# Gated two-branch convolution layer with feed-forward network and final norm

A Trainium2 kernel in Tile, and a series of changes to it. Each change is traced through the code, then its result is given.

The kernel runs one layer over 256 prompt and 64 sample tokens, with the 2048 features held as 16 chunks of 128 partitions. Weight pieces are loaded by DMA into `raw` tiles, ScalarE and VectorE split them into high and low F32R parts, and TensorE adds three products per block into one of six `acc` PSUM banks. Post functions then gate, convolve, normalise and add the accumulators, and `hilo` splits the next operand. In `run_rows` the last 256 output features are finished with tokens on partitions, in two prompt blocks and one sample block, and the class `Out` normalises and stores them with the other 14 chunks. The framework derives semaphores and slots from tile accesses, while `tc.issue_after` and the chain in `dve` fix the order on single engines.

## The inputs

The reference program's inputs, by name, type and shape:

~~~text
x_prompt: float32 [1, 256, 2048]
x_sample: float32 [8, 8, 2048]
state_conv_a: float32 [1, 8, 2, 2048]
state_conv_b: float32 [1, 8, 30, 2048]
norm_mix_g: float32 [1, 2048]
w_in: float32 [1, 2048, 14336]
conv_a_w: float32 [1, 3, 2048]
w_out_a: float32 [1, 2048, 2048]
conv_b_w: float32 [1, 31, 2048]
conv_b_bias: float32 [1, 2048]
ln_b_g: float32 [1, 2048]
ln_b_b: float32 [1, 2048]
w_out_b: float32 [1, 2048, 2048]
w_o: float32 [1, 2048, 2048]
norm_ffn_g: float32 [1, 2048]
w_gate: float32 [1, 2048, 5632]
w_up: float32 [1, 2048, 5632]
w_down: float32 [1, 5632, 2048]
final_norm_g: float32 [2048]
~~~

## The kernel

This version passes the check below. Parts that the changes do not touch are left out, as marked.

~~~python
from contextlib import ExitStack
import concourse.bass as bass
import concourse.tile as tile
from concourse import mybir
from concourse.masks import make_identity
from concourse._compat import with_exitstack
F32 = mybir.dt.float32
F32R = mybir.dt.float32r
I32 = mybir.dt.int32
AF = mybir.ActivationFunctionType
ALU = mybir.AluOpType
PSUM = bass.MemoryType.PSUM
P = 128
D = 2048
NC = D // P
T = 320
TP = 256
SB, SS = 8, 8
TS = SB * SS
WA, WB = 3, 31
DFF = 5632
NF = DFF // P
RMS_EPS = 1e-6
LN_EPS = 1e-5
KP = 4
KE = 6
NB = 256
RAW_BUFS = 5
SPL_BUFS = 3
SLOTS = 100
DMA_AHEAD = 4
SPL_AHEAD = 2
@with_exitstack
def trunk_kernel(ctx: ExitStack, tc: tile.TileContext, a):
    nc = tc.nc
    ve, ac, te = nc.vector, nc.scalar, nc.tensor
    const = ctx.enter_context(tc.tile_pool(name="const", bufs=1))
    io = ctx.enter_context(tc.tile_pool(name="io", bufs=1))
    wp = ctx.enter_context(tc.tile_pool(name="wp", bufs=SPL_BUFS))
    cp = ctx.enter_context(tc.tile_pool(name="cp", bufs=SLOTS))
    sm = ctx.enter_context(tc.tile_pool(name="sm", bufs=1))
    ps_acc = ctx.enter_context(tc.tile_pool(name="ps_acc", bufs=6, space=PSUM))
    ps_t = ctx.enter_context(tc.tile_pool(name="ps_t", bufs=2, space=PSUM))
    uid = [0]
    def nm(s):
        uid[0] += 1
        return f"{s}_{uid[0]}"
    def slot(s, dt=F32, shape=(P, T)):
        return cp.tile(list(shape), dt, tag="c", name=nm(s))
    def pst(s, shape=(P, 512)):
        return ps_t.tile(list(shape), F32, tag="t", name=nm(s))
    HT = T // 2
    blk = [(0, P), (HT, P), (P, TS)]
    def alt(t):
        return t.rearrange("p (a b) -> p b a", a=2)
    def seq2(t):
        return t.rearrange("p (b a) -> p b a", a=2)
    def smp(t):
        return t.rearrange("p (a b) -> p a b", a=2)[:, :, P:HT]
    def two(t):
        return t.rearrange("p (a b) -> p a b", a=2)
    HD = D // 2
    Q = 32
# ... lines 64 to 66 left out
    W = T + 3 * NB
    lead = const.tile([P, NC + T], F32, name="lead")
    opening = io.tile([P, 2 * D], F32, tag="pair", name="opening")
    xone = io.tile([P, D], F32, tag="one", name="xone")
# ... lines 71 to 84 left out
    def load_x(c, n=1):
        if c < 10:
            o = xone[:, (c - 4) * T : (c + n - 4) * T]
            for i in range(n):
                xc[c + i] = o[:, i * T : (i + 1) * T]
        else:
            o = xc[c] = slot("xc")
        sp.dma_start(out=o, in_=a["xs"][:, c * T : (c + n) * T])
# ... lines 93 to 98 left out
    ident = const.tile([P, P], F32, name="ident")
    make_identity(nc, ident)
    ones = const.tile([P, P], F32, name="ones")
    nc.gpsimd.memset(ones, 1.0)
    warm = const.tile([P, 1], F32, name="warm")
    prm = const.tile([P, 5 * P], F32, name="prm")
    def load_params():
        with tc.issue_after(last_load[0].ins):
            nc.sync.dma_start(out=prm[:, 0:624], in_=a["prm"])
    def col(i):
        return prm[:, i : i + 1]
# ... lines 110 to 119 left out
    def unit(w, n0, k0, nk, acts, post, nj=2):
        u = {"post": post, "acts": acts, "nk": nk, "nj": nj, "pieces": []}
        for k in range(0, nk, KP):
            q = {"w": w, "n0": n0, "k0": k0 + k, "ka": k, "n": min(KP, nk - k), "nb": nj * P}
            u["pieces"].append(len(pieces))
            pieces.append(q)
        units.append(u)
    def group(specs):
        us = []
        for w, n0, acts, post in specs:
            us.append({"post": post, "acts": acts, "nk": NC, "nj": 2, "pieces": []})
            units.append(us[-1])
        for k in range(0, NC, KP):
            for u, (w, n0, _, _) in zip(us, specs):
                u["pieces"].append(len(pieces))
                pieces.append({"w": w, "n0": n0, "k0": k, "ka": k, "n": KP, "nb": NB})
        return us
# ... lines 137 to 140 left out
    def load_part(i, k, k1, eng):
        q = pieces[i]
        if "raw" not in q:
            q["raw"] = wp.tile([P, KP, NB], F32, tag="raw", bufs=RAW_BUFS, name=nm("raw"))
        last_load[0] = eng.dma_start(
            out=q["raw"][:, k:k1, :], in_=q["w"][q["n0"] // NB, :, q["k0"] + k : q["k0"] + k1, :]
        )
        return last_load[0].ins
    def load_to(i):
        while nload[0] <= min(i, len(pieces) - 1):
            load_part(nload[0], 0, pieces[nload[0]]["n"], sp)
            if nload[0] in after_load:
                after_load[nload[0]]()
            nload[0] += 1
    def split_to(i):
        while nsplit[0] <= min(i, len(pieces) - 1):
# ... lines 157 to 170 left out
            h = wp.tile([P, KP, NB], F32R, tag="whi", name=nm("whi"))
            l = wp.tile([P, KP, NB], F32R, tag="wlo", name=nm("wlo"))
# ... lines 173 to 177 left out
    def split(q, k0, k1):
        last_split["ac"] = hi_part(q, k0, k1)
        last_split["ve"] = lo_part(q, k0, k1)
    def hi_part(q, k0, k1):
        ks = slice(k0, k1)
        return ac.copy(out=q["hi"][:, ks, :], in_=q["raw"][:, ks, :]).ins
    def lo_part(q, k0, k1):
        ks = slice(k0, k1)
        return ve.tensor_tensor(
            out=q["lo"][:, ks, :], in0=q["raw"][:, ks, :], in1=q["hi"][:, ks, :].bitcast(F32), op=ALU.subtract
        ).ins
    late = []
    def flush_late():
        for f in late:
            f()
        late.clear()
    bg = []
    credit = [0.0]
    def pump(us):
        credit[0] = min(credit[0], 0.0) + us
        while bg and credit[0] > 0:
            c, f = bg.pop(0)
            f()
            credit[0] -= c
    def drain():
        pump(1e9)
        credit[0] = 0.0
    def begin(u):
        acc = [ps_acc.tile([P, 512], F32, tag="acc", name=nm("acc")) for _ in range(u["nj"])]
# ... lines 207 to 209 left out
        def prod(q, k, j, which=None):
            kk = q["ka"] + k
            wh = q["hi"][:, k, j * P : (j + 1) * P]
            wl = q["lo"][:, k, j * P : (j + 1) * P]
            o = acc[j][:, :T]
            if which in (None, 0):
                last = te.matmul(o, wh, hi_(kk), start=(kk == 0), stop=False)
            if which in (None, 1):
                last = te.matmul(o, wh, lo_(kk), start=False, stop=False)
            if which in (None, 2):
                last = te.matmul(o, wl, hi_(kk), start=False, stop=(kk == nk - 1))
            return last.ins
# ... lines 222 to 277 left out
    def hilo(val, s, halved=False):
        ho, vi = (lambda t: t, lambda t: t) if halved else (alt, seq2)
        h = slot(s + "h", F32R)
        l = slot(s + "l", F32R)
        ac.copy(out=ho(h), in_=vi(val))
        ve.tensor_tensor(out=ho(l), in0=vi(val), in1=ho(h.bitcast(F32)), op=ALU.subtract)
        return h, l
    def rsqrt(v, y, t, shape):
        s = tuple(slice(0, x) for x in shape)
        vv, yy, tt = v[s], y[s], t[s]
        ve.tensor_scalar(out=tt.bitcast(I32), in0=vv.bitcast(I32), scalar1=1, scalar2=None, op0=ALU.logical_shift_right)
        ve.tensor_scalar(
            out=yy.bitcast(I32), in0=tt.bitcast(I32), scalar1=-1.0, scalar2=float(0x5F3759DF), op0=ALU.mult, op1=ALU.add
        )
        for _ in range(3):
            ve.tensor_tensor(out=tt, in0=yy, in1=vv, op=ALU.mult)
            ve.scalar_tensor_tensor(out=tt, in0=tt, scalar=-0.5, in1=yy, op0=ALU.mult, op1=ALU.mult)
            ve.scalar_tensor_tensor(out=yy, in0=tt, scalar=1.5, in1=yy, op0=ALU.add, op1=ALU.mult)
    NQ = T // Q
    stat = sm.tile([P, 6 * NQ], F32, name="stat")
    def sc(i):
        return stat[:, i * NQ : (i + 1) * NQ]
    def token_sums(v):
        ft = slot("ft")
        ve.transpose(out=ft, in_=v)
        ve.tensor_reduce(
            out=sc(0), in_=ft.rearrange("p (b t) -> p b t", t=Q), op=ALU.add, axis=mybir.AxisListType.X
        )
        for n in (2 * Q, Q):
            for p0 in range(0, P, 2 * n):
                ve.tensor_copy(out=sc(1)[p0 : p0 + n], in_=sc(0)[p0 + n : p0 + 2 * n])
                ve.tensor_copy(out=sc(1)[p0 + n : p0 + 2 * n], in_=sc(0)[p0 : p0 + n])
            ve.tensor_tensor(out=sc(0), in0=sc(0), in1=sc(1), op=ALU.add)
        return sc(0)
    def over_partitions(out, v):
        ft = slot("ft")
        ve.tensor_copy(out=ft.rearrange("p (b t) -> p b t", t=Q), in_=v.unsqueeze(2).broadcast_to((P, NQ, Q)))
        ve.transpose(out=out, in_=ft)
    def token_rsqrt(v, eps):
        tot = token_sums(v)
        ve.tensor_scalar(out=sc(2), in0=tot, scalar1=1.0 / D, scalar2=eps, op0=ALU.mult, op1=ALU.add)
        rsqrt(sc(2), sc(3), sc(4), (P, NQ))
        return sc(3)
    def csum(dst, src, c):
        if c == 0:
            return ve.tensor_copy(out=dst, in_=src).ins
        return ve.tensor_tensor(out=dst, in0=dst, in1=src, op=ALU.add).ins
    rst = sm.tile([P, 3], F32, name="rst")
    rtmp = sm.tile([P, 3], F32, name="rtmp")
    rb = sm.tile([P, T], F32, name="rb")
    lnacc = sm.tile([P, T], F32, name="lnacc")
    lnr = sm.tile([P, T], F32, name="lnr")
# ... lines 330 to 332 left out
    def x_chunk(c):
        r_hi[c] = slot("rh", F32R)
        r_lo[c] = slot("rl", F32R)
        if c < 2:
            x_last["ve"] = ve.tensor_scalar(out=r_hi[c], in0=xc[c], scalar1=g_mix(c), scalar2=None, op0=ALU.mult).ins
        else:
            x_last["ac"] = ac.activation(out=r_hi[c], in_=xc[c], func=AF.Copy, scale=g_mix(c)).ins
        x_last["ve"] = ve.scalar_tensor_tensor(
            out=r_lo[c], in0=xc[c], scalar=g_mix(c), in1=r_hi[c].bitcast(F32), op0=ALU.mult, op1=ALU.subtract
        ).ins
    def x_square(c):
        q = slot("sq")
        x_last["ac"] = ac.activation(out=q, in_=xc[c], func=AF.Square).ins
        x_last["ve"] = csum(lnacc, q, c)
    rbh = []
    def x_factor():
        tot = token_sums(lnacc)
        v, r, y, t = sc(2), sc(3), sc(4), sc(5)
        ve.tensor_scalar(out=v, in0=tot, scalar1=1.0 / D, scalar2=RMS_EPS, op0=ALU.mult, op1=ALU.add)
        ac.activation(out=r, in_=v, func=AF.Sqrt)
        ac.activation(out=warm, in_=r[:, 0:1], func=AF.Sigmoid)
        ve.reciprocal(out=y, in_=r)
        ve.tensor_tensor(out=t, in0=v, in1=y, op=ALU.mult)
# ... lines 356 to 360 left out
    def x_norm(c):
        hr = slot("hr")
        ve.scalar_tensor_tensor(out=hr, in0=xc[c], scalar=g_mix(c), in1=rbh[0], op0=ALU.mult, op1=ALU.mult)
        h_hi[c], h_lo[c] = hilo(hr, "h", True)
# ... lines 365 to 368 left out
    def load_states(b):
        for c in (2 * b, 2 * b + 1):
            ex[c] = slot("ext", shape=(P, SB, WB - 1))
            with tc.issue_after(last_load[0].ins):
                nc.sync.dma_start(out=ex[c], in_=a["sb"][c])
    def states_through():
        with tc.issue_after(last_load[0].ins):
            nc.sync.dma_start(out=a["nb_old"], in_=a["state_conv_b"][0, :, SS : WB - 1, :])
    w_in = a["w_in"]
    O_B, O_C, O_V, O_GA, O_GB, O_SA, O_SB = (i * D for i in range(7))
    cb = [None] * NC
    sg = {}
    def conv_b_tasks(c, up):
        tasks = []
        win = []
        def first():
            if win_[0] is None:
                win_[0] = io.tile([P, 2, D], F32, tag="pair", name=nm("win"))
# ... lines 387 to 390 left out
            for i in range(5):
                g0 = 4 - i
                g1 = T // SS if i == 4 else TP // SS
                last = ac.copy(out=w[:, g0:g1, 8 * i : 8 * i + 8], in_=ub[:, 0 : g1 - g0, :]).ins
            with tc.issue_after(last):
                ac.copy(out=w[:, TP // SS :, 2:32], in_=ex[c])
            cb[c] = slot("cb")
            ac.activation(out=cb[c], in_=up, func=AF.Identity, scale=w_cb(WB - 1, c), bias=b_cb(c))
        def tap(j):
            o = cb[c].rearrange("p (g t) -> p g t", t=SS)
            ve.scalar_tensor_tensor(out=o, in0=win[0][:, :, j + 2 : j + 10], scalar=w_cb(j, c), in1=o, op0=ALU.mult, op1=ALU.add)
# ... lines 402 to 406 left out
    def post_gb(b, raw):
        def f(acc):
# ... lines 409 to 412 left out
            for j in range(2):
                s = slot("sg")
                if raw:
                    ve.tensor_tensor(out=s, in0=acc[j][:, :T], in1=rb, op=ALU.mult)
                    ac.activation(out=s, in_=s, func=AF.Sigmoid)
                else:
                    ac.activation(out=s, in_=acc[j][:, :T], func=AF.Sigmoid)
                sg[2 * b + j] = s
        return f
    def post_ga(b, raw):
        def f(acc):
            for j in range(2):
                c = 2 * b + j
                up = slot("up")
                ve.tensor_tensor(out=up, in0=acc[j][:, :T], in1=sg.pop(c), op=ALU.mult)
                if raw:
                    ve.tensor_tensor(out=up, in0=up, in1=rb, op=ALU.mult)
                nc.sync.dma_start(out=a["nb_new"][c], in_=up[:, TP - (WB - 1) : T])
                bg.extend(conv_b_tasks(c, up))
        return f
# ... lines 433 to 437 left out
    SR = SB * (WA - 1)
    def load_state_a():
        sta[0] = slot("sta", shape=(P, NC * SR))
        with tc.issue_after(last_load[0].ins):
            nc.sync.dma_start(out=sta[0], in_=a["sa"])
    def post_c(b):
        def f(acc):
            for j in range(2):
                s = slot("cs")
                ac.copy(out=s, in_=acc[j][:, :T])
                csb[2 * b + j] = s
        return f
    def post_v(b):
        def f(acc):
            for j in range(2):
                c = 2 * b + j
                cvp = slot("cvp")
                cve = slot("cve", shape=(P, SB, WA - 1 + SS))
                ac.copy(out=cve[:, :, 0 : WA - 1], in_=sta[0][:, c * SR : (c + 1) * SR].rearrange("p (b j) -> p b j", b=SB))
                ve.tensor_tensor(out=cvp, in0=acc[j][:, :T], in1=csb.pop(c), op=ALU.mult)
                ac.copy(out=cve[:, :, WA - 1 :], in_=cvp[:, TP:T].rearrange("p (b t) -> p b t", b=SB))
                if c == 0:
                    cvl[0] = slot("cvl", shape=(P, NC, 2 * (SB + 1)))
                ac.copy(
                    out=cvl[0][:, c].rearrange("p (i t) -> p i t", t=2),
                    in_=cvp[:, TP - SS : T].rearrange("p (i t) -> p i t", t=SS)[:, :, SS - 2 :],
                )
                if c == NC - 1:
                    nc.sync.dma_start(out=a["na"], in_=cvl[0])
                o = slot("ca")
                os_ = o[:, TP:T].rearrange("p (b t) -> p b t", b=SB)
                ac.activation(out=o, in_=cvp, func=AF.Copy, scale=w_ca(2, c))
                for t in (1, 0):
                    s_ = WA - 1 - t
# ... lines 472 to 476 left out
    def post_b(b):
        def f(acc):
            for j in range(2):
                c = 2 * b + j
                v = slot("av")
                ve.tensor_tensor(out=v, in0=acc[j][:, :T], in1=cva.pop(c), op=ALU.mult)
                a_hi[c], a_lo[c] = hilo(v, "a")
        return f
    mu = rb
    z_hi, z_lo = [None] * NC, [None] * NC
    def ln_tasks():
        tasks = []
        def mean():
            ve.tensor_scalar(out=sc(2), in0=token_sums(lnacc), scalar1=1.0 / D, scalar2=None, op0=ALU.mult)
        tasks.append((1.6, mean))
        tasks.append((0.9, lambda: over_partitions(mu, sc(2))))
        def center(c):
            with tc.issue_after(last_split["ve"]):
                ve.tensor_tensor(out=cb[c], in0=cb[c], in1=mu, op=ALU.subtract)
            q = slot("sq")
            ac.activation(out=q, in_=cb[c], func=AF.Square)
            csum(lnacc, q, c)
        for c in range(NC):
            tasks.append((0.8, lambda c=c: center(c)))
        tasks.append((2.4, lambda: token_rsqrt(lnacc, LN_EPS)))
        tasks.append((0.9, lambda: over_partitions(lnr, sc(3))))
        def norm(c):
            z = cb[c]
            with tc.issue_after(last_split["ve"]):
                ve.tensor_tensor(out=z, in0=z, in1=lnr, op=ALU.mult)
            s = slot("sz")
            ac.activation(out=s, in_=z, func=AF.Sigmoid, scale=g_ln(c), bias=b_ln(c))
            ve.tensor_scalar(out=z, in0=z, scalar1=g_ln(c), scalar2=b_ln(c), op0=ALU.mult, op1=ALU.add)
            ve.tensor_tensor(out=z, in0=z, in1=s, op=ALU.mult)
# ... lines 511 to 513 left out
    def zsplit(c):
        z_hi[c], z_lo[c] = hilo(cb[c], "z")
# ... lines 516 to 518 left out
    def post_gate(b):
        def f(acc):
            for j in range(2):
                s = slot("gt")
                ac.activation(out=s, in_=acc[j][:, :T], func=AF.Sigmoid)
                gts[2 * b + j] = s
        return f
    def post_ya(b):
        def f(acc):
            for j in range(2):
                c = 2 * b + j
                m_a[c] = slot("ma")
                ve.tensor_tensor(out=m_a[c], in0=acc[j][:, :T], in1=gts.pop(c), op=ALU.mult)
        return f
    def post_yb(b):
        def f(acc):
            for j in range(2):
                c = 2 * b + j
                t = slot("mt")
                ve.tensor_tensor(out=t, in0=acc[j][:, :T], in1=gts.pop(c), op=ALU.mult)
                ve.tensor_tensor(out=t, in0=t, in1=m_a[c], op=ALU.add)
                m_hi[c], m_lo[c] = hilo(t, "m")
        return f
    x2 = [None] * NC
    g_hi, g_lo = [None] * NC, [None] * NC
    facc, rf = lnacc, lnr
    def post_o(b):
        def f(acc):
            for j in range(2):
                c = 2 * b + j
                xr = slot("xr")
                nc.sync.dma_start(out=xr, in_=a["x"][:, c * T : (c + 1) * T])
                x2[c] = slot("x2")
                ve.tensor_tensor(out=x2[c], in0=acc[j][:, :T], in1=xr, op=ALU.add)
                h = slot("gh", F32R)
                l = slot("gl", F32R)
                ac.activation(out=alt(h), in_=seq2(x2[c]), func=AF.Copy, scale=g_ffn(c))
                ve.scalar_tensor_tensor(
                    out=alt(l), in0=seq2(x2[c]), scalar=g_ffn(c), in1=alt(h.bitcast(F32)), op0=ALU.mult, op1=ALU.subtract
                )
                g_hi[c], g_lo[c] = h, l
                q = slot("sq")
                ac.activation(out=q, in_=x2[c], func=AF.Square)
                csum(facc, q, c)
        return f
    def ffn_stat():
        over_partitions(rf, token_rsqrt(facc, RMS_EPS))
    f_hi, f_lo = [None] * NF, [None] * NF
    fp = {}
    def post_g(f0):
        def f(acc):
            for j in range(2):
                t = slot("ft")
                s = slot("fs")
                ve.tensor_tensor(out=t, in0=acc[j][:, :T], in1=rf, op=ALU.mult)
                ac.activation(out=s, in_=t, func=AF.Sigmoid)
                ve.tensor_tensor(out=t, in0=t, in1=s, op=ALU.mult)
                ve.tensor_tensor(out=t, in0=t, in1=rf, op=ALU.mult)
                fp[f0 + j] = t
        return f
    def post_u(f0):
        def f(acc):
            for j in range(2):
                t = fp.pop(f0 + j)
                ve.tensor_tensor(out=t, in0=acc[j][:, :T], in1=t, op=ALU.mult)
                f_hi[f0 + j], f_lo[f0 + j] = hilo(t, "f")
        return f
    def post_d1(b):
        def f(acc):
            for j in range(2):
                c = 2 * b + j
                o = x2[c]
                if c < CT:
                    ve.tensor_tensor(out=o, in0=acc[j][:, :T], in1=o, op=ALU.add)
                else:
                    x2[c] = slot("x3")
                    ve.tensor_tensor(out=alt(x2[c]), in0=seq2(acc[j][:, :T]), in1=seq2(o), op=ALU.add)
        return f
    xgt = []
    def xg(c, t0=0, n=T):
        t, k = (xgt[0], c) if c < 12 else (xgt[1], c - 12)
        return t[:, k * T + t0 : k * T + t0 + n]
    def post_part(acc):
        for j in range(2):
            o = x2[CT + j]
            ve.tensor_tensor(out=alt(o), in0=seq2(acc[j][:, :T]), in1=alt(o), op=ALU.add)
    def post_d2(c0, n):
        def f(acc):
            if not xgt:
                xgt.extend((io.tile([P, 2 * D], F32, tag="pair", name=nm("xg")), io.tile([P, D], F32, tag="one", name=nm("xg"))))
            for j in range(n):
# ... lines 610 to 612 left out
                q = slot("sq")
                ac.activation(out=q, in_=x3, func=AF.Square)
                ve.tensor_scalar(out=xg(c), in0=x3, scalar1=g_fin(c), scalar2=-0.5, op0=ALU.mult, op1=ALU.mult)
                csum(facc, q, c)
                if c == 0:
                    ac.activation(out=warm, in_=facc[:, 0:1], func=AF.Sqrt)
            for k in range(2 * c0, min(2 * c0 + 4, NR)):
                pack(k)
        return f
    CT = NC - 2
    HF = NF // 2
    HR, NR = HF + KE, HF - KE
# ... lines 625 to 627 left out
    sqp = sm.tile([P, 3], F32, name="sqp")
    sqt = sm.tile([P, 3], F32, name="sqt")
    sqv = sm.tile([P, 3], F32, name="sqv")
    fold = sm.tile([P, P], F32R, name="fold")
    mine = sm.tile([P, 3, NQ], F32, name="mine")
    own = sm.tile([P, 3, NQ], F32, name="own")
    def pack(k):
        pk.append(slot("pk", F32R, (P, 3 * TS)))
        for i, v in enumerate((f_lo, f_hi, f_hi)):
            ac.copy(out=two(pk[k][:, i * TS : (i + 1) * TS]), in_=smp(v[HR + k]))
    def end_prep(n):
        if n == 0:
            t = slot("gfin", shape=(P, NB))
            nc.sync.dma_start(out=t, in_=a["final_norm_g"][CT * P : D].partition_broadcast(P))
            ve.tensor_scalar(out=t, in0=t, scalar1=-0.5, scalar2=None, op0=ALU.mult)
            gfin.append(t)
            ve.memset(mine, 0.0)
            for i, g in enumerate(QB):
                for b in range(P // Q):
                    ve.memset(mine[b * Q : (b + 1) * Q, i, g[b % len(g)] : g[b % len(g)] + 1], 1.0)
            for h in (0, TS):
                nc.gpsimd.tensor_tensor(out=fold[:, h : h + TS], in0=ident[:, 0:TS], in1=ident[:, TS:P], op=ALU.add)
    QB = ((0, 1, 2, 3), (5, 6, 7, 8), (4, 9))
    def turn_prep(n):
        if n == 0:
            xt.append(io.tile([P, D], F32, tag="one", name=nm("xt")))
            for j in range(2):
                ve.transpose(out=xt[0][:, j * T : (j + 1) * T], in_=x2[CT + j])
            xrow.extend(slot("xrow") for _ in range(3))
            nc.gpsimd.memset(xrow[2][TS:P, :NB], 0.0)
            return
        v = xt[0][:, : 2 * T].rearrange("p (j t) -> p j t", j=2)
        moves = [(i, b, a_) for i in range(3) for b in range(len(QB[i])) for a_ in range(P // Q)]
        with tc.issue_after(last_split["ac"]), tc.issue_after(last_split["ve"]):
            for m, (i, b, a_) in enumerate(moves[(n - 1) * 8 : n * 8]):
                o = xrow[i][b * Q : (b + 1) * Q, :NB].rearrange("p (j t) -> p j t", j=2)
                (ac.copy, ve.tensor_copy)[m % 2](
                    out=o[:, :, a_ * Q : (a_ + 1) * Q], in_=v[a_ * Q : (a_ + 1) * Q, :, QB[i][b] * Q : (QB[i][b] + 1) * Q]
                )
    def seed(n):
        if n in (1, 2, 3):
            acc_end.append(ps_acc.tile([P, 512], F32, tag="acc", name=nm("acc")))
            ac.copy(out=acc_end[-1][:, :NB], in_=xrow[n - 1][:, :NB])
    def run_rows(u):
        acc = acc_end
        accw = ps_acc.tile([P, 512], F32, tag="acc", name=nm("acc"))
        def part_of(q, s, k):
            return alt(q[s][k] if "apart" in q else q[s][:, k, :])
        def block(i, q, k):
            kk = q["ka"] + k
            h, l, o = f_hi[HR + kk], f_lo[HR + kk], acc[i][:, :NB]
            wh, wl = part_of(q, "hi", k), part_of(q, "lo", k)
            t0 = blk[i][0]
            en = kk == NR - 1
            te.matmul(o, h[:, t0 : t0 + P], wh, start=False, stop=False, skip_group_check=True)
            te.matmul(o, l[:, t0 : t0 + P], wh, start=False, stop=False, skip_group_check=True)
            last_mm[0] = te.matmul(o, h[:, t0 : t0 + P], wl, start=False, stop=en, skip_group_check=True).ins
        def packed(kk):
            return pk[kk][:, 0:P]
# ... lines 687 to 690 left out
        ends = [(pi, k) for pi in u["pieces"] for k in range(pieces[pi]["n"])]
        def blocks(i, k0, k1):
            with tc.issue_after(last_mm[0]):
                for pi, k in ends[k0:k1]:
                    block(i, pieces[pi], k)
        A, B, S = Out(0, acc[0]), Out(1, acc[1]), Out(2, accw)
        n_ = len(ends)
        def high():
            with tc.issue_after(last_mm[0]):
                for x, (pi, k) in enumerate(ends):
                    last_mm[0] = te.matmul(
                        acc[2][:, :NB], packed(pieces[pi]["ka"] + k), part_of(pieces[pi], "hi", k), start=False,
                        stop=(x == n_ - 1), skip_group_check=True,
                    ).ins
        def low():
            with tc.issue_after(last_mm[0]):
                for x, (pi, k) in enumerate(ends):
                    last_mm[0] = te.matmul(
                        accw[:, :NB], pk[pieces[pi]["ka"] + k][:, TS : TS + P],
                        part_of(pieces[pi], "lo", k), start=(x == 0),
                        stop=False, skip_group_check=True,
                    ).ins
        zh, zl = slot("zh", F32R), slot("zl", F32R)
        def folded():
            with tc.issue_after(last_mm[0]):
                for z in (zh, zl):
                    last_mm[0] = te.matmul(
                        accw[:, :NB], fold, z[:, :NB], start=False, stop=(z is zl), skip_group_check=True
                    ).ins
        blocks(0, 0, 8)
        row_sums()
        blocks(0, 8, n_)
        A.squares()
        A.factor()
        A.rows()
        blocks(1, 0, 8)
        A.spread()
        A.part(0, 4)
        A.part(4, 8)
        A.part(8, CT)
        blocks(1, 8, n_)
        B.squares()
        B.factor()
        B.rows()
        high()
        B.spread()
        B.part(0, 8)
        ac.copy(out=zh[:, :NB], in_=acc[2][:, :NB])
        S.dve(ve.tensor_tensor, out=zl[:, :NB], in0=acc[2][:, :NB], in1=zh[:, :NB].bitcast(F32), op=ALU.subtract)
        B.part(8, CT)
        S.gather()
        low()
        folded()
        S.squares()
        S.turn()
        S.factor()
        S.scaled()
    def row_sums():
        ve.tensor_scalar(out=sc(2), in0=token_sums(facc), scalar1=1.0 / D, scalar2=RMS_EPS, op0=ALU.mult, op1=ALU.add)
        ve.tensor_tensor(out=own, in0=sc(2).unsqueeze(1).broadcast_to((P, 3, NQ)), in1=mine, op=ALU.mult)
        ve.tensor_reduce(out=sqp, in_=own, op=ALU.add, axis=mybir.AxisListType.X)
    dv = [None]
    class Out:
        def __init__(self, i, acc):
            self.i, self.n, self.t0 = i, blk[i][1], blk[i][0]
            self.s = slice(i, i + 1)
            self.q = rst[:, self.s]
            self.y = acc[:, :NB]
            self.acc = acc
            self.dst = (None, a[f"y_{i}"] if i < 2 else None, a[f"t_{i}"])
            self.out = [None, None]
        def dve(self, f, **kw):
            if dv[0] is None:
                dv[0] = f(**kw).ins
            else:
                with tc.issue_after(dv[0]):
                    dv[0] = f(**kw).ins
        def squares(self):
            junk = slot("junk", shape=(P, NB))
            ac.activation(out=junk, in_=self.y, func=AF.Square, scale=D**-0.5, accum_out=sqt[:, self.s])
        def factor(self):
            q, s, n = self.q, self.s, P
            self.root = ac.activation(out=rtmp[:n, s], in_=sqt[:n, s], func=AF.Sqrt, bias=sqp[:n, s]).ins
            v = sqv[:n, s]
            self.dve(ve.tensor_tensor, out=v, in0=sqt[:n, s], in1=sqp[:n, s], op=ALU.add)
            self.dve(ve.reciprocal, out=q, in_=rtmp[:n, s])
            self.dve(ve.scalar_tensor_tensor, out=rtmp[:n, s], in0=q, scalar=v, in1=q, op0=ALU.mult, op1=ALU.mult)
            self.dve(ve.scalar_tensor_tensor, out=q, in0=rtmp[:n, s], scalar=-3.0, in1=q, op0=ALU.add, op1=ALU.mult)
        def spread(self):
            self.rb = pst("rbp", (P, P))[:, : self.n]
            with tc.issue_after(last_mm[0]):
                last_mm[0] = te.matmul(
                    self.rb, self.q[: self.n].broadcast_to((self.n, P)), ident[: self.n, : self.n], is_transpose=True,
                    start=True, stop=True,
                ).ins
        def rows(self):
            o = slot("yr", shape=(P, NB))
            self.dve(ve.scalar_tensor_tensor, out=o, in0=self.y, scalar=self.q, in1=gfin[0], op0=ALU.mult, op1=ALU.mult)
            nc.sync.dma_start(out=self.dst[2], in_=o)
        def gather(self):
            self.cols = []
            for t, c, n in ((xgt[0], 0, 4), (xgt[0], 4, 4), (xgt[0], 8, 4), (xgt[1], 12, CT - 12)):
                c0 = (c - 12 if c >= 12 else c) * T
                o = slot("cols", shape=(P, n * TS))
                ac.copy(
                    out=o.rearrange("p (c a t) -> p c a t", c=n, a=2),
                    in_=t[:, c0 : c0 + n * T].rearrange("p (c a t) -> p c a t", c=n, a=2)[:, :, :, P:HT],
                )
                self.cols += [o[:, i : i + P] for i in range(0, n * TS, P)]
        def turn(self):
            self.rows_ = [ps_acc.tile([P, 512], F32, tag="acc", name=nm("acc")) for _ in range(2)]
            with tc.issue_after(last_mm[0]):
                for k in (3, 4, 5, 6, 0, 1, 2):
                    r, m = (1, k - 3) if k > 2 else (0, k)
                    last = te.matmul(
                        self.rows_[r][:, m * P : (m + 1) * P], self.cols[k], ident,
                        is_transpose=True, start=(m == 0), stop=True, skip_group_check=True,
                    ).ins
            last_mm[0] = last
        def scaled(self):
            o = wp.tile([P, KP * NB], F32, tag="raw", bufs=RAW_BUFS, name=nm("yo"))
            w, w2 = 3 * P, 7 * P
            with tc.issue_after(self.root):
                ac.copy(out=o[:, w:w2], in_=self.rows_[1])
            ac.activation(out=o[:, :w], in_=self.rows_[0][:, :w], func=AF.Copy, scale=self.q)
            nc.scalar.dma_start(out=self.dst[2][:, :w], in_=o[:, :w])
            for c in (slice(w, w + 2 * P), slice(w + 2 * P, w2)):
                self.dve(ve.tensor_scalar, out=o[:, c], in0=o[:, c], scalar1=self.q, scalar2=None, op0=ALU.mult)
                nc.sync.dma_start(out=self.dst[2][:, c], in_=o[:, c])
            e = slot("ye", shape=(P, NB))[:TS]
            self.dve(
                ve.scalar_tensor_tensor, out=e, in0=self.y[:TS], scalar=self.q[:TS], in1=gfin[0][:TS], op0=ALU.mult, op1=ALU.mult
            )
            nc.sync.dma_start(out=a["t_3"], in_=e)
        def part(self, c0, c1, eng=nc.sync):
            n, w = self.n, 1024 // self.n
            while c0 < c1:
                h = c0 * n // 1024
                e = min(c1, 12 if c0 < 12 else CT, (h + 1) * w)
                if self.out[h] is None:
                    self.out[h] = wp.tile([P, KP * NB], F32, tag="raw", bufs=RAW_BUFS, name=nm("yo"))
                o = self.out[h][:, (c0 - h * w) * n : (e - h * w) * n]
                t, k = (xgt[0], c0) if c0 < 12 else (xgt[1], c0 - 12)
                v = t[:, k * T : (k + e - c0) * T].rearrange("p (c t) -> p c t", t=T)[:, :, self.t0 : self.t0 + n]
                r = self.rb.unsqueeze(1).broadcast_to((P, e - c0, n))
                self.dve(ve.tensor_tensor, out=o.rearrange("p (c t) -> p c t", t=n), in0=v, in1=r, op=ALU.mult)
                eng.dma_start(out=self.dst[1][:, c0:e, :], in_=o)
                c0 = e
    wg, wu, wd = a["w_gate"], a["w_up"], a["w_down"]
    seq = []
    def add(w, n0, k0, nk, acts, post, budget, nj=2, **kw):
        unit(w, n0, k0, nk, acts, post, nj)
        seq.append((len(units) - 1, budget, kw))
    def mark(f):
        seq.append((f, 0, None))
    def in_turn(f, *v):
        with tc.issue_after(x_last["ac"]), tc.issue_after(x_last["ve"]):
            return f(*v)
    def open_split(m, k):
        q = pieces[m]
        for c0, c1 in ((0, P), (P, NB)) if (m, k) == (0, 0) else ((0, NB),):
            h = ac.copy(out=q["hi"][:, k, c0:c1], in_=opened[m][k][:, c0:c1])
        l = ve.tensor_tensor(out=q["lo"][:, k, :], in0=opened[m][k], in1=q["hi"][:, k, :].bitcast(F32), op=ALU.subtract)
        x_last["ac"], x_last["ve"] = h.ins, l.ins
# ... lines 855 to 857 left out
    def at_start(r, m, k):
        if (r, m) == (0, 0):
            if k == 0:
                with tc.issue_after(warmed_act.ins):
                    x_chunk(0)
                    x_last["ac"] = warmed_act.ins
            else:
                in_turn(x_chunk, k)
            for i in range(3):
# ... lines 867 to 889 left out
    def pre_h(base, of):
        def f(n):
            for c in range((base + n) * NC // of, (base + n + 1) * NC // of):
                x_norm(c)
        return f
# ... lines 895 to 924 left out
    for half in range(2):
# ... lines 926 to 930 left out
        if half == 0:
            for b in range(NC // 2):
                add(wd, b * NB, 0, HF, acts, post_d1(b), 0)
        else:
            add(wd, CT * P, HF, KE, acts, post_part, 0)
            for b in range(CT // 2):
# ... lines 937 to 942 left out
    with tc.issue_after(warmed):
        warmed_act = ac.activation(out=warm, in_=ones[:, 0:1], func=AF.Sqrt)
    nload[0] = 3
    load_x(4, 2)
    load_to(3)
    load_x(6, 2)
    load_to(5)
    load_x(8, 2)
    after_load[6] = lambda: (load_x(10), load_x(11))
    after_load[7] = lambda: (load_x(12), load_x(13), load_x(14), load_x(15))
    load_to(6)
    split_to(2)
    run_group(first_units, at_start)
    for what, budget, kw in seq:
        if callable(what):
            what()
        else:
            run(units[what], budget, **kw)
_WS = ["w_in", "w_out_a", "w_out_b", "w_o", "w_gate", "w_up", "w_down"]
_OUTS = [
    ("y_0", (P, NC - 2, P)),
    ("y_1", (P, NC - 2, P)),
    ("t_0", (P, NB)),
    ("t_1", (P, NB)),
    ("t_2", (P, (NC // 2 - 1) * P)),
    ("t_3", (TS, NB)),
    ("na", (P, NC, (SB + 1) * (WA - 1))),
    ("nb_new", (NC, P, WB - 1 + TS)),
    ("nb_old", (SB, WB - 1 - SS, D)),
]
def _rows(np, x):
    return x.reshape(-1, NC, P).transpose(2, 1, 0)
def _halved(np, x):
    return np.concatenate([x[..., 0::2], x[..., 1::2]], axis=-1)
def _lay_in(np, i):
    f = {k: np.asarray(v) for k, v in i.items()}
    o = {}
    for n in _WS:
        w = f[n].reshape(f[n].shape[-2:])
        o[n] = w.reshape(w.shape[0] // P, P, -1, NB).transpose(2, 1, 0, 3)
    x = np.concatenate([f["x_prompt"].reshape(TP, D), f["x_sample"].reshape(TS, D)])
    xr = _rows(np, x)
    o["x"] = xr.reshape(P, NC * T)
    xs = _halved(np, xr)
    o["xs"] = xs.reshape(P, NC * T)
    w = o["w_in"]
    first = [w[n // NB, :, 0:KP] for n in (4 * D, 3 * D, 4 * D + NB)]
    o["op0"] = np.concatenate([_rows(np, f["norm_mix_g"]).reshape(P, NC), xs[:, 0]], axis=1)
    o["op1"] = np.concatenate([v[:, 0] for v in first], axis=1)
    o["op2"] = np.stack([np.concatenate([xs[:, k]] + [v[:, k] for v in first], axis=1) for k in range(1, KP)])
    end = o["w_down"][-1]
    o["w_down"] = np.concatenate(
        [o["w_down"][:-1], np.concatenate([end[:, : NF // 2 + KE], _halved(np, end[:, NF // 2 + KE :])], axis=1)[None]]
    )
    names = ("final_norm_g", "norm_ffn_g", "conv_b_bias", "ln_b_g", "ln_b_b", "conv_a_w", "conv_b_w")
    rows = np.concatenate([f[n].reshape(-1, P) for n in names])
    o["prm"] = rows.T
    o["sa"] = _rows(np, f["state_conv_a"]).reshape(P, -1)
    o["sb"] = _rows(np, f["state_conv_b"]).transpose(1, 0, 2)
    o["state_conv_b"] = f["state_conv_b"]
    o["final_norm_g"] = f["final_norm_g"]
    return {k: np.ascontiguousarray(v) for k, v in o.items()}
def _lay_out(np, y):
    def rows(v, n):
        return v.reshape(NC, P, n).transpose(2, 0, 1).reshape(n, D)
    na = rows(y["na"].transpose(1, 0, 2), (SB + 1) * (WA - 1))
    nb = rows(y["nb_new"], WB - 1 + TS)
    new = nb[WB - 1 :].reshape(SB, SS, D)
    samples = y["t_2"].reshape(2, TS, NC // 2 - 1, P).transpose(1, 2, 0, 3).reshape(TS, D - NB)
    samples = np.concatenate([samples, y["t_3"]], axis=1)
    yb = [
        np.concatenate([y[f"y_{i}"].transpose(2, 1, 0).reshape(n, -1), y[f"t_{i}"]], axis=1)
        for i, n in enumerate((P, P))
    ] + [samples]
    return (
        np.stack(yb[:2], axis=1).reshape(1, TP, D),
        np.stack([yb[2][: TS // 2], yb[2][TS // 2 :]], axis=1).reshape(SB, SS, D),
        np.ascontiguousarray(na[: WA - 1])[None, None],
        np.ascontiguousarray(nb[: WB - 1])[None, None],
        np.ascontiguousarray(na[WA - 1 :]).reshape(1, SB, WA - 1, D),
        np.concatenate([y["nb_old"], new], axis=1)[None],
    )
def kernel(**inputs):
    import numpy as _np
    import concourse.bacc as _bacc
    import concourse.tile as _tile
    from concourse import mybir as _mybir
    from concourse.bass_utils import run_bass_kernel_spmd as _run
    nc = _bacc.Bacc("TRN2", target_bir_lowering=False, num_devices=1)
    arrays, args = {}, {}
    for name, x in _lay_in(_np, inputs).items():
        arrays[f"in_{name}"] = x
        args[name] = nc.dram_tensor(f"in_{name}", x.shape, _mybir.dt.from_np(x.dtype), kind="ExternalInput").ap()
    for name, shape in _OUTS:
        args[name] = nc.dram_tensor(f"out_{name}", shape, F32, kind="ExternalOutput").ap()
# ... lines 1038 to 1042 left out
~~~

## The check

Each version is built for the chip and then run in the instruction-level simulator with its race detector on. The run must end, and the outputs must be finite and agree with the reference within bounds. A version can fail by a data race (a PSUM bank conflict among them), a semaphore race, a deadlock, NaN or inf, wrong values, a read of memory that it has not written, or a refusal by the build. The simulator fills memory that was never written with NaN and refuses most reads of bytes that still belong to an earlier tile. Tile gives a tile its slot at its first write; tiles of one tag take their slots in the order in which the code first writes them, while other ready work may be reordered; a deadlock over slots is found when the kernel is built.

## Change 1, to the kernel above

~~~diff
--- before.py
+++ after.py
@@ -809,19 +809,18 @@
             last_mm[0] = last
         def scaled(self):
             o = wp.tile([P, KP * NB], F32, tag="raw", bufs=RAW_BUFS, name=nm("yo"))
-            w, w2 = 3 * P, 7 * P
+            m, w2 = slice(4 * P, 7 * P), 7 * P
             with tc.issue_after(self.root):
-                ac.copy(out=o[:, w:w2], in_=self.rows_[1])
-            ac.activation(out=o[:, :w], in_=self.rows_[0][:, :w], func=AF.Copy, scale=self.q)
-            nc.scalar.dma_start(out=self.dst[2][:, :w], in_=o[:, :w])
-            for c in (slice(w, w + 2 * P), slice(w + 2 * P, w2)):
-                self.dve(ve.tensor_scalar, out=o[:, c], in0=o[:, c], scalar1=self.q, scalar2=None, op0=ALU.mult)
-                nc.sync.dma_start(out=self.dst[2][:, c], in_=o[:, c])
+                ac.copy(out=o[:, m], in_=self.rows_[1][:, : 3 * P])
+            ac.activation(out=o[:, : 4 * P], in_=self.rows_[0], func=AF.Copy, scale=self.q)
+            nc.scalar.dma_start(out=self.dst[2][:, : 4 * P], in_=o[:, : 4 * P])
+            self.dve(ve.tensor_scalar, out=o[:, m], in0=o[:, m], scalar1=self.q, scalar2=None, op0=ALU.mult)
+            nc.sync.dma_start(out=self.dst[2][:, m], in_=o[:, m])
             e = slot("ye", shape=(P, NB))[:TS]
             self.dve(
                 ve.scalar_tensor_tensor, out=e, in0=self.y[:TS], scalar=self.q[:TS], in1=gfin[0][:TS], op0=ALU.mult, op1=ALU.mult
             )
-            nc.sync.dma_start(out=a["t_3"], in_=e)
+            nc.sync.dma_start(out=self.dst[2].rearrange("(h s) c -> s h c", h=2)[:, :, w2:], in_=two(e))
         def part(self, c0, c1, eng=nc.sync):
             n, w = self.n, 1024 // self.n
             while c0 < c1:
@@ -964,8 +963,7 @@
     ("y_1", (P, NC - 2, P)),
     ("t_0", (P, NB)),
     ("t_1", (P, NB)),
-    ("t_2", (P, (NC // 2 - 1) * P)),
-    ("t_3", (TS, NB)),
+    ("t_2", (P, NC // 2 * P)),
     ("na", (P, NC, (SB + 1) * (WA - 1))),
     ("nb_new", (NC, P, WB - 1 + TS)),
     ("nb_old", (SB, WB - 1 - SS, D)),
@@ -1008,8 +1006,7 @@
     na = rows(y["na"].transpose(1, 0, 2), (SB + 1) * (WA - 1))
     nb = rows(y["nb_new"], WB - 1 + TS)
     new = nb[WB - 1 :].reshape(SB, SS, D)
-    samples = y["t_2"].reshape(2, TS, NC // 2 - 1, P).transpose(1, 2, 0, 3).reshape(TS, D - NB)
-    samples = np.concatenate([samples, y["t_3"]], axis=1)
+    samples = y["t_2"].reshape(2, TS, NC // 2, P).transpose(1, 2, 0, 3).reshape(TS, D)
     yb = [
         np.concatenate([y[f"y_{i}"].transpose(2, 1, 0).reshape(n, -1), y[f"t_{i}"]], axis=1)
         for i, n in enumerate((P, P))
~~~

The change makes `scaled` treat the transposed sample rows as four blocks from `rows_[0]` and three from `rows_[1]`, and stores `e` into widened `t_2` instead of `t_3`. Two things are to be checked: whether the rearranged store of `e` puts each value where `_lay_out` reads it, and whether every block `scaled` reads from `rows_[0]` and `rows_[1]` is the one `turn` wrote there.

`self.dst[2].rearrange("(h s) c -> s h c", h=2)[:, :, w2:]` names row 64h + s, column 896 + c of `t_2`, and `two(e)` supplies `e[s, 128h + c]` for it. `_lay_out` reshapes `t_2` to (2, 64, 8, 128), so its transpose puts that element at sample s, feature 1792 + 128h + c. The store of `e` agrees with its reader.

`turn` still uses `r, m = (1, k - 3) if k > 2 else (0, k)`. Blocks 0 to 2 fill columns 0 to 383 of `rows_[0]`, and blocks 3 to 6 fill all 512 columns of `rows_[1]`. The line `ac.activation(out=o[:, : 4 * P], in_=self.rows_[0], func=AF.Copy, scale=self.q)` reads 512 columns. Columns 384 to 511 of that tile have no writer, so the activation reads unwritten PSUM.

A second fault is that `self.rows_[1][:, : 3 * P]` holds blocks 3 to 5 and is copied to the columns of blocks 4 to 6. Those columns are written, so the misplacement could show only in compared outputs, and the unwritten read is met first.

Verdict: it reads memory that it has not written, or goes out of bounds.

Result: the version read memory that it had not written, or went out of bounds.

~~~text
RuntimeError: Attempt to read data for psum tensor acc_2848_20836 (id: 288) accessed memory that's partially uninitialized
~~~

## Change 2, to the kernel above

~~~diff
--- before.py
+++ after.py
@@ -821,7 +821,7 @@
             self.dve(
                 ve.scalar_tensor_tensor, out=e, in0=self.y[:TS], scalar=self.q[:TS], in1=gfin[0][:TS], op0=ALU.mult, op1=ALU.mult
             )
-            nc.sync.dma_start(out=a["t_3"], in_=e)
+            nc.sync.dma_start(out=self.dst[2].rearrange("(h s) c -> s h c", h=2)[:, :, w2:], in_=two(e))
         def part(self, c0, c1, eng=nc.sync):
             n, w = self.n, 1024 // self.n
             while c0 < c1:
@@ -964,8 +964,7 @@
     ("y_1", (P, NC - 2, P)),
     ("t_0", (P, NB)),
     ("t_1", (P, NB)),
-    ("t_2", (P, (NC // 2 - 1) * P)),
-    ("t_3", (TS, NB)),
+    ("t_2", (P, NC // 2 * P)),
     ("na", (P, NC, (SB + 1) * (WA - 1))),
     ("nb_new", (NC, P, WB - 1 + TS)),
     ("nb_old", (SB, WB - 1 - SS, D)),
@@ -1008,8 +1007,7 @@
     na = rows(y["na"].transpose(1, 0, 2), (SB + 1) * (WA - 1))
     nb = rows(y["nb_new"], WB - 1 + TS)
     new = nb[WB - 1 :].reshape(SB, SS, D)
-    samples = y["t_2"].reshape(2, TS, NC // 2 - 1, P).transpose(1, 2, 0, 3).reshape(TS, D - NB)
-    samples = np.concatenate([samples, y["t_3"]], axis=1)
+    samples = y["t_2"].reshape(2, TS, NC // 2, P).transpose(1, 2, 0, 3).reshape(TS, D)
     yb = [
         np.concatenate([y[f"y_{i}"].transpose(2, 1, 0).reshape(n, -1), y[f"t_{i}"]], axis=1)
         for i, n in enumerate((P, P))
~~~

The change drops the output `t_3`, widens `t_2` to eight blocks of `P` columns, and stores `e` into the last block through a rearranged view. Two things are to be checked: whether the element order of that view and `two(e)` agrees with the reshape and transpose in `_lay_out`, and whether the stores in `scaled` together write every element of `t_2` exactly once.

The view `self.dst[2].rearrange("(h s) c -> s h c", h=2)[:, :, w2:]` has shape 64 by 2 by 128, and `two(e)` has the same. Element (s, h, c) carries `e[s, 128h + c]` to row 64h + s, column 896 + c. `_lay_out` reads `t_2` as (2, 64, 8, 128) and transposes it to sample, block, half, feature, so block 7 yields feature 1792 + 128h + c of sample s. That is column 128h + c of the last 256 features, which is what `e` holds.

In `scaled`, `w` is 384 and `w2` is 896. The store on `nc.scalar` covers columns 0 to 383, the loop's two stores cover 384 to 639 and 640 to 895, each over 128 rows. The store of `e` covers columns 896 to 1023 and, over h and s, all 128 rows. The declared shape `(P, NC // 2 * P)` is 128 by 1024, so every element has one writer, and disjoint stores need no order among themselves. `Out` is built for 0, 1 and 2 only, so `t_3` has no user left.

Verdict: it passes the check.

Result: the version passed the check.

## Change 3, on top of change 2

~~~diff
--- before.py
+++ after.py
@@ -728,15 +728,16 @@
         A.part(0, 4)
         A.part(4, 8)
         A.part(8, CT)
-        blocks(1, 8, n_)
+        blocks(1, n_ - 10, n_)
         B.squares()
         B.factor()
         B.rows()
         high()
         B.spread()
-        B.part(0, 8)
+        B.part(0, 4)
         ac.copy(out=zh[:, :NB], in_=acc[2][:, :NB])
         S.dve(ve.tensor_tensor, out=zl[:, :NB], in0=acc[2][:, :NB], in1=zh[:, :NB].bitcast(F32), op=ALU.subtract)
+        B.part(4, 8)
         B.part(8, CT)
         S.gather()
         low()
@@ -746,9 +747,24 @@
         S.factor()
         S.scaled()
     def row_sums():
-        ve.tensor_scalar(out=sc(2), in0=token_sums(facc), scalar1=1.0 / D, scalar2=RMS_EPS, op0=ALU.mult, op1=ALU.add)
-        ve.tensor_tensor(out=own, in0=sc(2).unsqueeze(1).broadcast_to((P, 3, NQ)), in1=mine, op=ALU.mult)
-        ve.tensor_reduce(out=sqp, in_=own, op=ALU.add, axis=mybir.AxisListType.X)
+        ft = slot("ft")
+        ve.transpose(out=ft, in_=facc)
+        nb = T // Q
+        rs = slot("rs")
+        ve.tensor_reduce(
+            out=rs[:, :nb], in_=ft.rearrange("p (b t) -> p b t", t=Q), op=ALU.add, axis=mybir.AxisListType.X
+        )
+        for a_ in range(1, P // Q):
+            ac.copy(out=rs[:Q, a_ * nb : (a_ + 1) * nb], in_=rs[a_ * Q : (a_ + 1) * Q, :nb])
+        tot = rs[:Q, 64 : 64 + nb]
+        ve.tensor_reduce(
+            out=tot, in_=rs[:Q, : 4 * nb].rearrange("p (a b) -> p b a", b=nb), op=ALU.add, axis=mybir.AxisListType.X
+        )
+        ve.tensor_scalar(out=tot, in0=tot, scalar1=1.0 / D, scalar2=RMS_EPS, op0=ALU.mult, op1=ALU.add)
+        for b in range(P // Q):
+            for i in range(3):
+                g = QB[i][b % len(QB[i])]
+                ac.copy(out=sqp[b * Q : (b + 1) * Q, i : i + 1], in_=tot[:, g : g + 1])
     dv = [None]
     class Out:
         def __init__(self, i, acc):
@@ -800,8 +816,8 @@
         def turn(self):
             self.rows_ = [ps_acc.tile([P, 512], F32, tag="acc", name=nm("acc")) for _ in range(2)]
             with tc.issue_after(last_mm[0]):
-                for k in (3, 4, 5, 6, 0, 1, 2):
-                    r, m = (1, k - 3) if k > 2 else (0, k)
+                for k in (4, 5, 6, 0, 1, 2, 3):
+                    r, m = k // 4, k % 4
                     last = te.matmul(
                         self.rows_[r][:, m * P : (m + 1) * P], self.cols[k], ident,
                         is_transpose=True, start=(m == 0), stop=True, skip_group_check=True,
@@ -809,14 +825,13 @@
             last_mm[0] = last
         def scaled(self):
             o = wp.tile([P, KP * NB], F32, tag="raw", bufs=RAW_BUFS, name=nm("yo"))
-            w, w2 = 3 * P, 7 * P
+            m, w2 = slice(4 * P, 7 * P), 7 * P
             with tc.issue_after(self.root):
-                ac.copy(out=o[:, w:w2], in_=self.rows_[1])
-            ac.activation(out=o[:, :w], in_=self.rows_[0][:, :w], func=AF.Copy, scale=self.q)
-            nc.scalar.dma_start(out=self.dst[2][:, :w], in_=o[:, :w])
-            for c in (slice(w, w + 2 * P), slice(w + 2 * P, w2)):
-                self.dve(ve.tensor_scalar, out=o[:, c], in0=o[:, c], scalar1=self.q, scalar2=None, op0=ALU.mult)
-                nc.sync.dma_start(out=self.dst[2][:, c], in_=o[:, c])
+                ac.copy(out=o[:, m], in_=self.rows_[1][:, : 3 * P])
+            ac.activation(out=o[:, : 4 * P], in_=self.rows_[0], func=AF.Copy, scale=self.q)
+            nc.scalar.dma_start(out=self.dst[2][:, : 4 * P], in_=o[:, : 4 * P])
+            self.dve(ve.tensor_scalar, out=o[:, m], in0=o[:, m], scalar1=self.q, scalar2=None, op0=ALU.mult)
+            nc.sync.dma_start(out=self.dst[2][:, m], in_=o[:, m])
             e = slot("ye", shape=(P, NB))[:TS]
             self.dve(
                 ve.scalar_tensor_tensor, out=e, in0=self.y[:TS], scalar=self.q[:TS], in1=gfin[0][:TS], op0=ALU.mult, op1=ALU.mult
~~~

The change rewrites `row_sums` without `mine`, moves the `blocks(1, ...)` boundary, splits `B.part(0, 8)`, and regroups `turn` and `scaled` as four and three blocks. Two things are to be checked: whether the two `blocks(1, ...)` calls add each entry of `ends` to `acc[1]` exactly once, and whether `row_sums` leaves in each `sqp` element the sum of the token that `QB` assigns it.

`NR` is 22 - 6 = 16, and `en = kk == NR - 1` ends the group at index 15, so `n_` is 16 and `n_ - 10` is 6. The first call is still `blocks(1, 0, 8)`, covering entries 0 to 7. The second, `blocks(1, n_ - 10, n_)`, covers 6 to 15. Every matmul in `block` has `start=False`, so entries 6 and 7 add all three products to `acc[1]` twice.

In `row_sums`, the transpose works on 32 by 32 blocks, as the Trainium skill's page on VectorE states. The first reduction leaves four partial sums per token, the copies bring them to partitions 0 to 31, and `tot[r, g]` is the sum of token 32g + r. The last copies give `sqp` the column chosen by `QB`, so this place holds.

`blk[1]` starts at `HT`, the odd tokens in the halved order. Their last 256 prompt features therefore contain two of the 44 `DFF` blocks twice, far above rounding. `B.squares()` carries the error into the scale of all their features.

Verdict: it gives wrong values.

Result: the version gave wrong values.

~~~text
output 0 (1, 256, 2048): relative error 5.291e-02 (under 2e-2 is asked for); farthest at (0, 101, 1841): 5.032515525817871 for 1.6543668508529663
output 1 (8, 8, 2048): relative error 2.231e-06 (under 2e-2 is asked for); farthest at (7, 5, 1072): -1.2603886127471924 for -1.2604178190231323
output 2 (1, 1, 2, 2048): relative error 1.220e-06 (under 2e-2 is asked for); farthest at (0, 0, 0, 176): -5.448607921600342 for -5.44862699508667
output 3 (1, 1, 30, 2048): relative error 9.114e-07 (under 2e-2 is asked for); farthest at (0, 0, 24, 275): 2.1123640537261963 for 2.1123697757720947
output 4 (1, 8, 2, 2048): relative error 1.186e-06 (under 2e-2 is asked for); farthest at (0, 3, 1, 77): -7.186098575592041 for -7.186081886291504
[cut]
~~~

## Change 4, on top of change 2

~~~diff
--- before.py
+++ after.py
@@ -800,8 +800,8 @@
         def turn(self):
             self.rows_ = [ps_acc.tile([P, 512], F32, tag="acc", name=nm("acc")) for _ in range(2)]
             with tc.issue_after(last_mm[0]):
-                for k in (3, 4, 5, 6, 0, 1, 2):
-                    r, m = (1, k - 3) if k > 2 else (0, k)
+                for k in (4, 5, 6, 0, 1, 2, 3):
+                    r, m = k // 4, k % 4
                     last = te.matmul(
                         self.rows_[r][:, m * P : (m + 1) * P], self.cols[k], ident,
                         is_transpose=True, start=(m == 0), stop=True, skip_group_check=True,
@@ -809,14 +809,13 @@
             last_mm[0] = last
         def scaled(self):
             o = wp.tile([P, KP * NB], F32, tag="raw", bufs=RAW_BUFS, name=nm("yo"))
-            w, w2 = 3 * P, 7 * P
+            m, w2 = slice(4 * P, 7 * P), 7 * P
             with tc.issue_after(self.root):
-                ac.copy(out=o[:, w:w2], in_=self.rows_[1])
-            ac.activation(out=o[:, :w], in_=self.rows_[0][:, :w], func=AF.Copy, scale=self.q)
-            nc.scalar.dma_start(out=self.dst[2][:, :w], in_=o[:, :w])
-            for c in (slice(w, w + 2 * P), slice(w + 2 * P, w2)):
-                self.dve(ve.tensor_scalar, out=o[:, c], in0=o[:, c], scalar1=self.q, scalar2=None, op0=ALU.mult)
-                nc.sync.dma_start(out=self.dst[2][:, c], in_=o[:, c])
+                ac.copy(out=o[:, m], in_=self.rows_[1][:, : 3 * P])
+            ac.activation(out=o[:, : 4 * P], in_=self.rows_[0], func=AF.Copy, scale=self.q)
+            nc.scalar.dma_start(out=self.dst[2][:, : 4 * P], in_=o[:, : 4 * P])
+            self.dve(ve.tensor_scalar, out=o[:, m], in0=o[:, m], scalar1=self.q, scalar2=None, op0=ALU.mult)
+            nc.sync.dma_start(out=self.dst[2][:, m], in_=o[:, m])
             e = slot("ye", shape=(P, NB))[:TS]
             self.dve(
                 ve.scalar_tensor_tensor, out=e, in0=self.y[:TS], scalar=self.q[:TS], in1=gfin[0][:TS], op0=ALU.mult, op1=ALU.mult
~~~

The change regroups the seven transposes of `turn` as four blocks in `rows_[0]` and three in `rows_[1]`, and `scaled` evacuates, scales and stores them in two parts. Two things are to be checked: whether each block written by `turn` reaches its own `P` columns of `o`, and whether each column of `o` is multiplied by `self.q` exactly once before its store.

`turn` sends `cols[k]` to `rows_[k // 4]` at column 128 (k % 4). Blocks 0 to 3 fill the 512 columns of `rows_[0]`, and blocks 4 to 6 fill columns 0 to 383 of `rows_[1]`. `start=(m == 0)` is set for k = 4 and k = 0, each the first into its bank. The Trainium skill's PSUM page says that this flag clears the bits of a whole bank, not data, so later blocks overwrite their own clear columns. `scaled` reads exactly the written 512 and 384 columns. They go to `o` at 0 to 511 and 512 to 895, so block k sits at column 128k.

The activation applies `scale=self.q` to columns 0 to 511 on the way out of PSUM, and the store on `nc.scalar` follows it. `ac.copy` moves columns 512 to 895 unscaled, and one `ve.tensor_scalar` multiplies them in place before the store on `nc.sync`. The ranges are disjoint, and the framework orders copy, multiply and store through `o`, so each column is scaled once.

Verdict: it passes the check.

Result: the version passed the check.

## Change 5, on top of change 4

~~~diff
--- before.py
+++ after.py
@@ -723,20 +723,21 @@
         A.squares()
         A.factor()
         A.rows()
-        blocks(1, 0, 8)
+        blocks(1, 0, n_ - 10)
         A.spread()
         A.part(0, 4)
         A.part(4, 8)
         A.part(8, CT)
-        blocks(1, 8, n_)
+        blocks(1, n_ - 10, n_)
         B.squares()
         B.factor()
         B.rows()
         high()
         B.spread()
-        B.part(0, 8)
+        B.part(0, 4)
         ac.copy(out=zh[:, :NB], in_=acc[2][:, :NB])
         S.dve(ve.tensor_tensor, out=zl[:, :NB], in0=acc[2][:, :NB], in1=zh[:, :NB].bitcast(F32), op=ALU.subtract)
+        B.part(4, 8)
         B.part(8, CT)
         S.gather()
         low()
~~~

The change moves the boundary between the two `blocks(1, ...)` calls to `n_ - 10` and splits `B.part(0, 8)` around the computation of `zh` and `zl`. Two things are to be checked: whether the two calls add every entry of `ends` to `acc[1]` exactly once, and whether `B.part(0, 4)` and `B.part(4, 8)` fill and store disjoint halves of the same `self.out[0]` tile.

`NR` is 22 - 6 = 16 and `en = kk == NR - 1` closes the group at index 15, so `n_` is 16 and the boundary is 6. The calls cover entries 0 to 5 and 6 to 15, so all sixteen are added once, with the stop flag in the second call. Between them on TensorE comes `A.spread()`, whose `start=True` transpose writes a tile of the `ps_t` pool. That is another bank, so the partial sum in `acc[1]` and its written bits stay.

For `B`, `n` is 128 and `w` is 8. `B.part(0, 4)` has `h` = 0 and `e` = 4, so it allocates `self.out[0]` and fills columns 0 to 511. `B.part(4, 8)` has `h` = 4 * 128 // 1024 = 0, finds the tile present and fills columns 512 to 1023. The stores go to chunks 0 to 3 and 4 to 7 of `y_1`. The subtraction for `zl` now sits between them in the `dve` chain. Its operands come from `high()` and `zh`, and `high()` precedes `B.spread()`, so no wait runs backwards.

Verdict: it passes the check.

Result: the version passed the check.

## Change 6, on top of change 2

~~~diff
--- before.py
+++ after.py
@@ -800,8 +800,8 @@
         def turn(self):
             self.rows_ = [ps_acc.tile([P, 512], F32, tag="acc", name=nm("acc")) for _ in range(2)]
             with tc.issue_after(last_mm[0]):
-                for k in (3, 4, 5, 6, 0, 1, 2):
-                    r, m = (1, k - 3) if k > 2 else (0, k)
+                for k in (4, 5, 6, 0, 1, 2, 3):
+                    r, m = k // 4, k % 4
                     last = te.matmul(
                         self.rows_[r][:, m * P : (m + 1) * P], self.cols[k], ident,
                         is_transpose=True, start=(m == 0), stop=True, skip_group_check=True,
~~~

The change makes `turn` place blocks 0 to 3 in `rows_[0]` and blocks 4 to 6 in `rows_[1]`, in a new issue order. Two things are to be checked: whether each start flag in the new order leaves the blocks already in its bank intact, and whether the column ranges that `scaled` reads from `rows_[0]` and `rows_[1]` are written and hold the blocks it stores.

The issue order is 4, 5, 6, 0, 1, 2, 3 with `r, m = k // 4, k % 4`. `start=(m == 0)` holds for k = 4, the first into `rows_[1]`, and for k = 0, the first into `rows_[0]`. The Trainium skill's PSUM page says that such a flag clears the written bits of the whole bank and leaves data. No earlier block of its bank exists at either point, so the flags do no harm.

`rows_[1]` now receives three blocks, in columns 0 to 383. `scaled` still has `w, w2 = 3 * P, 7 * P` and `ac.copy(out=o[:, w:w2], in_=self.rows_[1])`, which reads all 512 columns. Columns 384 to 511 of this tile have no writer, so the copy reads unwritten PSUM; a chip would deliver leftovers of the bank.

A second fault lies beside it: block 3 in `rows_[0][:, 384:512]` is never read, and blocks 4 to 6 land at `o` columns 384 to 767, the places of blocks 3 to 5. That could surface only in compared outputs, while the copy comes first.

Verdict: it reads memory that it has not written, or goes out of bounds.

Result: the version read memory that it had not written, or went out of bounds.

~~~text
RuntimeError: Attempt to read data for psum tensor acc_2849_20837 (id: 289) accessed memory that's partially uninitialized
~~~
